# A change to a kernel

A Trainium2 kernel in raw Bass. Each change is traced through the code before it is run; then its result is given, and at the end why.

## The inputs

From the reference program:

~~~python
D_MODEL = 1024
BATCH = 1
SEQ = 256
DEPTH = 2
HEAD_DIM = 64
ROPE_THETA = 10000.0
EPS = 1e-6
Q_BLOCK = 128
A_HEADS = 4
MOBA_BLOCK = 256
MOBA_TOPK = 3
B_HEADS = 8
B_KV_HEADS = 2
WINDOW = 128
C_HEADS = 4
C_HALF = HEAD_DIM // 2
N_BRANCH = 3
D_FF = 2816
CONV_W = 3
A_W = A_HEADS * HEAD_DIM
B_QW = B_HEADS * HEAD_DIM
B_KVW = B_KV_HEADS * HEAD_DIM
C_W = C_HEADS * HEAD_DIM
IN_SIZES = (A_W, A_W, A_W, B_QW, B_KVW, B_KVW, C_W, C_W, C_W, N_BRANCH * D_MODEL)
IN_COLS = sum(IN_SIZES)
SPLIT_POINTS = tuple(np.cumsum(IN_SIZES)[:-1].tolist())
DEPTH_2 = 4
N_MIXERS = 3
RET_HEADS = 4
RET_DK = D_MODEL // RET_HEADS
RET_DV = 2 * RET_DK
RET_CHUNK = 128
GN_EPS = 1e-5
LRU_WIDTH = (5 * D_MODEL) // 4
LRU_BLOCKS = 10
LRU_BLOCK_DIM = LRU_WIDTH // LRU_BLOCKS
CONV_WIDTH = 4
LRU_C = 8.0
MLA_HEADS = 8
MLA_NOPE = 128
MLA_ROPE = 64
MLA_V = 128
MLA_Q_RANK = 384
MLA_KV_RANK = 256
ATTN_BLOCK = 128
D_FF_2 = 4 * D_MODEL
ROPE_BASE = 10000.0
LN_EPS = 1e-5
RMS_EPS = 1e-6
def setup_inputs(seed=0):
    out = dict(first_inputs(seed))
    for name, value in second_inputs(seed + 1).items():
        if name != "x":
            out[name + "_2"] = value
    return out
def setup_inputs(seed=0):
    import zlib
    import numpy as np
    out = dict(_drawn_inputs(seed))
    spreads = {}
    factors = {'qn_a': 8.0,
     'kn_a': 8.0,
     'qn_b': 8.0,
     'kn_b': 8.0,
     'sinks': 7.847,
     'qn_c': 4.759,
     'kn_c': 4.295,
     'subln': 4.365,
     'mlp_norm': 3.463,
     'conv_b': 5.791,
     'ret_gn_g_2': 8.0,
     'lru_conv_b_2': 8.0,
     'lru_b_a_2': 8.0,
     'lru_b_x_2': 8.0,
     'mla_q_norm_2': 8.0,
     'mla_kv_norm_2': 8.0,
     'mla_w_uq_2': 3.663}
    for name, (base, spread) in spreads.items():
        noise = np.random.default_rng([zlib.crc32(name.encode()), seed]).standard_normal(out[name].shape)
        drawn = base * np.exp(spread * noise) if base else spread * noise
        out[name] = __import__('jax').numpy.asarray(drawn.astype(out[name].dtype))
    for name, factor in factors.items():
        out[name] = (out[name] * factor).astype(out[name].dtype)
    return out
~~~

## The kernel

This version passes the check below. Parts that the changes do not touch are left out, as marked.

~~~python
from contextlib import ExitStack
import numpy as np
import concourse.bass as bass
from concourse import mybir
ALU = mybir.AluOpType
ACT = mybir.ActivationFunctionType
F32 = mybir.dt.float32
F32R = mybir.dt.float32r
I32 = mybir.dt.int32
AX = mybir.AxisListType.X
P = 128
S = 256
TT = S // P
D = 1024
DT = D // P
DEPTH = 2
ROWS_DMAS = 5 * DEPTH
HD = 64
EPS = 1e-6
LN_EPS = 1e-5
ALPHA = (2.0 * 4) ** 0.25
A_H, B_H, B_KV, C_H = 4, 8, 2, 4
# ... lines 23 to 34 stand in the diff
NSLOT, SLOT = 5, 2048
AHEAD = 3
NBANK = 4
# ... lines 38 to 49 left out
PF = 192
G_RET, G_LCW, G_LCB, G_BA, G_BX, G_LAM, G_QN, G_KN = 0, 32, 72, 82, 92, 102, 112, 115
G_ALL = 117
NORMS = 8
TAIL, HALVES = 3, 2
T_QA, T_KA, T_QB, T_KB, T_QC, T_KC, T_SUB = 0, 64, 128, 192, 256, 288, 320
T_SINK, T_L = 384, 392
T_ALL = 520
def shape_constants():
# ... lines 59 to 66 left out
    for dim, cc, ss in ((HD, C_CC64, C_SS64), (32, C_CC32, C_SS32)):
# ... lines 68 to 70 left out
        for t in range(TT):
            rows = slice(t * P, (t + 1) * P)
# ... lines 73 to 109 left out
def plan():
    slots, banks, tabs, his = Ring(NSLOT), Ring(NBANK), Ring(1), Ring(1)
    def rows(name, tt):
        for h in range(HALVES):
            banks.take(name, (tt, h))
            his.take(name, (tt, h))
    def bank(name, ns, hi=False):
        for n in ns:
            banks.take(name, n)
            if hi:
                his.take(name, n)
# ... lines 121 to 135 stand in the diff
                bank(f"g{L}", [n])
        gate([0, 1])
# ... lines 138 to 168 left out
        slot(f"w_p{L}", [3])
        bank(f"m{L}", range(8, 12))
# ... lines 171 to 181 stand in the diff
            slot(f"up{L}", [(n, 0), (n, 1)])
            bank(f"up{L}", [(n, 0)])
# ... lines 184 to 186 left out
            if n < 9:
                slot(f"down{L}", [n])
# ... lines 189 to 199 stand in the diff
            slot(f"w1_{n}", [s])
            bank(f"w1_{n}", [s])
# ... lines 202 to 205 left out
        for s in range(1, 16):
            his.take(f"hid{n}", s)
# ... lines 208 to 224 stand in the diff
            bank(k + "o", [2 * h, 2 * h + 1])
            for c in (16 + 2 * h, 17 + 2 * h):
# ... lines 227 to 230 left out
    def layer_norm(n):
        tabs.take("ln", n, weight=32)
    retention(0)
# ... lines 234 to 247 stand in the diff
    tabs.take("lg", 0, weight=32)
    bank("lg", range(10))
# ... lines 250 to 294 left out
def build(nc, I, out):
    slots, banks, tabs, his = plan()
    with ExitStack() as ctx:
# ... lines 298 to 302 left out
        wlo = [sb(f"slot_lo_{r}", SLOT, dt=F32R) for r in range(NSLOT)]
        whi = [sb(f"slot_hi_{r}", SLOT, dt=F32R) for r in range(NSLOT)]
        raw = [nc.alloc_sbuf_tensor_at(f"slot{r}", [P, SLOT], F32, offset=base + r * SLOT * 4) for r in range(NSLOT)]
# ... lines 306 to 310 left out
        par = sb("par", DEPTH, PF)
# ... lines 312 to 319 left out
        bank = [ctx.enter_context(nc.psum_tensor(f"bank{r}", [P, 512], F32)) for r in range(NBANK)]
        acc = ctx.enter_context(nc.psum_tensor("acc", [P, TT, D], F32))
        def area(at, *shape):
            n = int(np.prod(shape))
            a = arena[:, at:at + n]
            if len(shape) == 2:
                return a.rearrange("p (a b) -> p a b", b=shape[1])
            if len(shape) == 3:
                return a.rearrange("p (a b c) -> p a b c", b=shape[1], c=shape[2])
            return a
# ... lines 330 to 343 left out
        tmab = [area(13312 + i * 1280, TT, 640) for i in range(2)]
        sqb = area(11264, TT, 640)
        y1 = xn
# ... lines 347 to 353 stand in the diff
        rq = area(0, 8, S)
        rk = area(2048, 8, S)
        ro = area(0, TT, 2048)
        rtm = area(4096, 4, 512)
        rv = area(6144, TT, 2048)
# ... lines 359 to 376 left out
        def parts(i, at, j, jat, *shape):
# ... lines 378 to 381 left out
        hT = parts(0, 0, 0, 2048, DT, S)
# ... lines 383 to 396 left out
        bank_read = [sem(f"bank_read{r}") for r in range(NBANK)]
# ... lines 398 to 403 left out
        V = {n: sem(n) for n in names}
        block = ctx.enter_context(nc.Block())
        def full(eng, u):
            eng.wait_ge(bank_full[u.r], u.uses + 1)
# ... lines 408 to 414 left out
            def ahead(self, u):
                self.upto(u.seq + AHEAD)
        def evacuated(eng, u):
            eng.wait_ge(bank_read[u.r], u.uses + 2)
        @block.sync
        def _(sp):
            def load(u, *moves):
                sp.wait_ge(slot_free[u.r], u.uses + 1)
                for dst, src in moves:
                    sp.dma_start(dst, src).then_inc(slot_full[u.r], 16)
            def columns(w, c, n=256, k=8):
                def at(r):
# ... lines 427 to 439 stand in the diff
            sp.dma_start(ident, I["consts"][:, C_ID:C_ID + P]).then_inc(V["ident_loaded"], 16)
            gain(0, "attn_norm", 0)
# ... lines 442 to 450 stand in the diff
                        if L:
                            sp.wait_ge(V["xn_ready"], 8)
# ... lines 453 to 461 left out
                put(slots[f"w_p{L}", 1], rows(of("w_pb"), 0))
                put(slots[f"w_p{L}", 2], rows(of("w_pb"), 256))
# ... lines 464 to 473 stand in the diff
                    gain(0, "attn_norm", 1)
                for s in range(9, 12):
                    put(slots[f"down{L}", s], rows(of("w_down"), (s - 1) * 256))
            for at, n, src in ((G_RET, 32, I["ret_gn_g_2"].rearrange("n (f p) -> (n f) p", p=P)),
# ... lines 478 to 484 left out
                sp.dma_start(grow[at:at + n, :], src).then_inc(V["grows_loaded"], 16)
            def layer_norm(n):
                u = tabs["ln", n]
                sp.wait_ge(V["tab_free"], u.uses + 1)
                for k, w in enumerate(("ln_g_2", "ln_b_2")):
                    sp.dma_start(tab[:, k * D:(k + 1) * D],
                                 I[w][n // 2, n % 2, :].rearrange("(o d) -> o d", o=1).to_broadcast([P, D]))\
# ... lines 492 to 509 stand in the diff
                for c in range(16, 24):
                    put(slots[k + "w", c], columns(w, c * 256))
                for c in range(8):
                    if c == 4:
                        layer_norm(6 if n else 0)
# ... lines 515 to 521 stand in the diff
                    for o, w in ((lwa, "lru_w_a_2"), (lwx, "lru_w_x_2")):
                        sp.dma_start(o, I[w][0].rearrange("n d e -> d n e")).then_inc(V["tab_full"], 16)
# ... lines 524 to 531 left out
            def part(u, per, at, w, c, n):
# ... lines 533 to 540 left out
            for i in range(4):
                u, w = slots["muq", i], I["mla_w_uq_2"][0]
                c0, c1 = (2 * i) * (NOPE + ROPE), (2 * i + 1) * (NOPE + ROPE)
# ... lines 544 to 559 left out
        def _(pe):
            done = []
            def mm(o, w, m, start=True, stop=True, inc=None, transpose=False):
                if transpose:
                    i = nc.tensor.transpose(o, w, ident)
                else:
                    i = nc.tensor.matmul(o, w, m, start=start, stop=stop)
                if inc is not None:
                    i.then_inc(inc, 1)
                elif done:
                    i.then_inc(done.pop(0), 1)
            def product(o, ws, ms, start, stop, inc=None):
                for i, (a, b) in enumerate(((0, 0), (0, 1), (1, 0))):
                    mm(o, ws(a), ms(b), start and i == 0, stop and i == 2, inc if i == 2 else None)
            def freed(u):
                done.append(slot_free[u.r])
# ... lines 576 to 581 left out
            def arrived(u):
                pe.wait_ge(slot_lo[u.r], u.uses + 1)
# ... lines 584 to 587 left out
            def open_bank(u):
                pe.wait_ge(bank_read[u.r], u.uses + 1)
                return bank[u.r], bank_full[u.r]
# ... lines 591 to 597 left out
            def token_major(u, b):
                arrived(u)
                o, end = open_bank(b)
# ... lines 601 to 606 stand in the diff
                    pe.wait_ge(ready, count + HALVES * tt + h + 1)
                    o, end = open_bank(banks[name, (tt, h)])
                    for j in range(4):
# ... lines 610 to 616 stand in the diff
                        turned(1)
                    for i, (u, b) in enumerate(pairs):
                        if tt == 0:
                            arrived(u)
                            opened[i] = open_bank(b)
                        o, end = opened[i]
                        token_rows(u, o, tt, end if tt else None,
# ... lines 624 to 635 stand in the diff
                    for k in range(DT):
                        product(o[:, j * S:(j + 1) * S], lambda i: w[i][:, k, j * P:(j + 1) * P],
# ... lines 638 to 661 left out
            def tail(us, lhs, ready, turned):
                for tt in range(TT):
                    for i, u in enumerate(us):
                        last = i == TAIL - 1
# ... lines 666 to 672 left out
            def project(name, n, lhs, ready, turned):
                def of(c):
                    return lambda i: lhs[i][:, 2 * c:2 * c + 2, :]
# ... lines 676 to 702 left out
            def softmax_scores(name, ms, pairs):
                for m in ms:
                    o, end = open_bank(banks[name, m])
                    ab = pairs(m)
                    for tt in range(TT):
                        c0, n = tt * P, (tt + 1) * P
# ... lines 709 to 722 left out
            def ln_turned(n):
                return lambda tt: rows_turned(f"ln{n}", x, tt, V["ln_scaled"], 4 * n)
            def x_turned(tt):
                rows_turned("x0", x, tt, V["x_halves"], 0)
            for L in range(DEPTH):
# ... lines 728 to 734 stand in the diff
                    for i in range(DEPTH):
# ... lines 736 to 743 stand in the diff
                def pairs(m):
                    if m < 4:
# ... lines 746 to 756 left out
                def probs(g, js, first):
# ... lines 758 to 761 left out
                    for j in range(len(js)):
                        src = sc1[:, g % 2, j if g < 3 else 2 * j, :]
# ... lines 764 to 807 left out
                for b, (ks, cs) in enumerate((((0, 1), (0,)), ((2, 3, 4, 5), (1, 2)), ((6, 7), (3,)))):
# ... lines 809 to 822 left out
                    for c in cs:
# ... lines 824 to 863 stand in the diff
                    for i, (kt, q0, c0, nq) in enumerate(((0, 0, 0, S), (1, P, S, P))):
# ... lines 865 to 872 stand in the diff
                        o, end = open_bank(banks[k + "o", 2 * h + tt])
                        weighted(o[:, :], rsd[:, h, :], lambda kt: rv[:, kt, h * RDV:(h + 1) * RDV], tt, end)
# ... lines 875 to 878 left out
                    transposes(banks[k + "t", i], ro, 2 * i)
# ... lines 880 to 891 stand in the diff
                o, end = open_bank(banks["lg", f])
                mm(o[:, 0:S], lwa[:, f, :], lu[:, f, :])
                mm(o[:, S:2 * S], lwx[:, f, :], lu[:, f, :], inc=end)
            done.append(V["tab_free"])
            for c in range(6, 10):
                two_tiles(slots["lw", c], banks["lw", c])
# ... lines 898 to 904 stand in the diff
                product(o[:, 0:S], lambda i: w[i][:, k, P:2 * P],
                        lambda i: hT[i][:, k, :], k == 0, k == DT - 1, end if k == DT - 1 else None)
# ... lines 907 to 912 left out
            for i in range(4):
# ... lines 914 to 921 left out
                if i % 2 == 0:
                    turned, turned_end = open_bank(banks["mq", 4 + i // 2])
# ... lines 924 to 982 left out
        SP, SPA, SPE, SPZ, SPZ2, SPQ = 384, 394, 404, 414, 424, 434
        BN, MV, LVAR, LSTD, LR = 444, 480, 488, 490, 492
        C_SSQ, C_VAR, C_STD, C_R = 496, 500, 504, 508
# ... lines 986 to 988 left out
        def sm(g, k, tt=None, j=None):
# ... lines 990 to 1015 left out
        def chunk_parts(c):
            where = {0: [(qk, 0)], 1: [(qk, 256)], 2: [(v1, V1A)], 3: [(qk, 512)], 4: [(qk, 768)],
# ... lines 1018 to 1023 stand in the diff
            def copy(o, i, u, func=ACT.Copy, **kw):
                return A(o, i, func, **kw).then_inc(bank_read[u.r], 1)
            def split(u):
                act.wait_ge(slot_full[u.r], u.fills)
                A(whi[u.r][:, 0:u.cols], raw[u.r][:, 0:u.cols], ACT.Copy).then_inc(slot_hi[u.r], 1)
            weights = Splitter(split)
            for tt in range(TT):
                act.dma_start(x[:, tt, :], I["x"][0, tt * P:(tt + 1) * P, :]).then_inc(V[f"x_loaded{tt}"], 16)
            for i in range(DEPTH):
                taps = I["conv_w"][i].rearrange("j (f p) -> (j f) p", p=P)
                for dst, src in ((prows[0:8, i, 0, :], I["attn_norm"][i].rearrange("(f p) -> f p", p=P)),
# ... lines 1035 to 1038 left out
                    act.dma_start(dst, src).then_inc(V["rows_loaded"], 16)
            act.dma_start(posi[:, :], I["positions_2"].to_broadcast([P, S])).then_inc(V["pos_loaded"], 16)
            for r in range(NBANK):
                act.sem_inc(bank_read[r], 1)
            def roots_next():
                A(col(JUNK), col(LEPS), ACT.Sqrt)
            def hi_rows(name, tt):
                for h in range(HALVES):
                    u = banks[name, (tt, h)]
                    full(act, u)
                    A(hT[0][:, 4 * h:4 * h + 4, tt * P:(tt + 1) * P], bank[u.r][:, :].rearrange("p (a s) -> p a s", s=P),
                      ACT.Copy).then_inc(V["hi_out"], 1)
            def back_copies(name, keys):
# ... lines 1052 to 1058 stand in the diff
                    if n:
                        act.wait_ge(V["x_ready"], 2 * (n - 1) + tt + 1)
                    else:
                        act.wait_ge(V[f"x_loaded{tt}"], 16)
                    A(xn[:, tt, :], x[:, tt, :], ACT.Square, accum_out=col(N_SSQ + tt)).then_inc(V["x_squared"], 1)
                    act.wait_ge(V["var_ready"], 2 * n + tt + 1)
                    A(col(N_STD + tt), col(N_VAR + tt), ACT.Sqrt).then_inc(V["std_ready"], 1)
# ... lines 1066 to 1068 left out
            def exps(maxed, probs, g, count, scale, sc, sink=False):
# ... lines 1070 to 1072 left out
                for tt in range(TT):
                    c0, c1 = tt * P, (2 * tt + 1) * P
# ... lines 1075 to 1085 left out
            for L in range(DEPTH):
# ... lines 1087 to 1089 left out
                def squares(k, o, c, n, h0, nh, chunks):
                    for chunk in chunks:
                        evacuated(act, banks[f"qkv{L}", chunk])
# ... lines 1093 to 1112 stand in the diff
                    full(act, u)
                    copy(gat[:, 2 * n:2 * n + 2, :], bank[u.r][:, :].rearrange("p (a s) -> p a s", s=S), u,
                         func=ACT.Sigmoid)
                def turned(js, g):
                    for i, j in enumerate(js):
                        u = banks[f"pt{L}", j]
                        full(act, u)
                        copy(pt1[:, g % 2, i, :], bank[u.r][:, 0:MAP], u)
# ... lines 1121 to 1129 left out
                for g, (js, gs) in enumerate((((0, 1, 2, 3), (4, 5)), ((4, 5, 6, 7), (6,)), ((8, 9, 10, 11), (7,)),
# ... lines 1131 to 1133 left out
                    if g == 0:
                        act.wait_ge(V["lam_in"], L + 1)
                        A(col(LAM_E, 2), col(LAM, 2), ACT.Exp).then_inc(V["lam_exp"], 1)
# ... lines 1137 to 1182 left out
            def copies(name, k, dst, func=ACT.Copy):
                u = banks[name, k]
                full(act, u)
                copy(dst, bank[u.r][:, :].rearrange("p (a s) -> p a s", s=dst.shape[-1]), u, func=func)
            def layer_norm(n, last=False):
                roots_next()
                for tt in range(TT):
# ... lines 1190 to 1192 left out
                    A(col(LSTD + tt), col(LSSQ + tt), ACT.Sqrt, scale=1.0 / D, bias=col(LEPS)).then_inc(V["ln_std"], 1)
                    if not last:
                        hi_rows(f"ln{n}", tt)
            def mlp(n):
                w1, w2 = f"w1_{n}", f"w2_{n}"
                def step(s, n):
# ... lines 1199 to 1207 left out
                    A(hid[0][:, s % 3, :, :], hq[:, s % 3, :, :], ACT.Copy).then_inc(V["hi_out"], 1)
# ... lines 1209 to 1212 left out
            def project(name, n):
                for c in range(n - 1):
# ... lines 1215 to 1231 stand in the diff
                    A(col(LSTD, 2), col(LVAR, 2), ACT.Sqrt).then_inc(V["gn_std"], 1)
                    copies(k + "w", 16 + 2 * h, rg[:, 4 * h:4 * h + 2, :], ACT.Silu)
                    weights.ahead(slots[k + "w", 17 + 2 * h])
                    copies(k + "w", 17 + 2 * h, rg[:, 4 * h + 2:4 * h + 4, :], ACT.Silu)
                for i in range(8):
                    evacuated(act, banks[k + "t", i])
                    A(ryT[0][:, 2 * i:2 * i + 2, :], rg[:, 2 * i:2 * i + 2, :], ACT.Copy).then_inc(V["hi_out"], 1)
                project(k + "wo", 8)
            act.wait_ge(V["angles_ready"], 1)
            A(trig[:, :, :], trig[:, :, :], ACT.Sin).then_inc(V["trig_ready"], 1)
# ... lines 1242 to 1246 left out
            weights.ahead(slots["r0wo", 7])
            mlp(0)
# ... lines 1249 to 1256 stand in the diff
                    f = 2 * c + j
                    i = A(lu[:, f, :], bank[u.r][:, j * S:(j + 1) * S], ACT.Identity,
                          scale=parg[:, G_LCW + 30 + f:G_LCW + 31 + f], bias=parg[:, G_LCB + f:G_LCB + f + 1])
                i.then_inc(V["conv_scaled"], 1)
# ... lines 1261 to 1268 left out
            for g in range(2):
# ... lines 1270 to 1274 left out
                A(lr[:, fs, :], la[:, fs, :], ACT.Square).then_inc(V["lru_exp"], 1)
                weights.ahead(slots["lw", 7 + g])
            for g in range(2):
                fs = slice(5 * g, 5 * g + 5)
                act.wait_ge(V["lru_ratio"], g + 1)
                A(lth[:, fs, :], lth[:, fs, :], ACT.Sqrt).then_inc(V["lru_root"], 1)
# ... lines 1281 to 1283 left out
            for g in range(2):
                fs = slice(5 * g, 5 * g + 5)
                act.wait_ge(V["lru_product"], g + 1)
                A(lyT[0][:, fs, :], lr[:, fs, :], ACT.Copy).then_inc(V["hi_out"], 1)
# ... lines 1288 to 1302 left out
            for i, (c0, n) in enumerate(((0, QR), (QR, KVR))):
                for tt in range(TT):
                    last = A(mcsq[:, tt, c0:c0 + n], mc[:, tt, c0:c0 + n], ACT.Square, accum_out=col(C_SSQ + 2 * i + tt))
# ... lines 1306 to 1339 left out
        def _(dve):
            T, TS, TTO = nc.vector.tensor_copy, nc.vector.tensor_scalar, nc.vector.tensor_tensor
            STT, RED = nc.vector.scalar_tensor_tensor, nc.vector.tensor_reduce
# ... lines 1343 to 1424 left out
            def angles(s):
                rows, even, odd = trig[:, :, :], trig[:, 0:4:2, :], trig[:, 1:4:2, :]
# ... lines 1427 to 1451 left out
                if s == 9:
                    d()
                    TS(rows, ang, 3.1415925, -3.1415925, ALU.min, ALU.max).then_inc(V["angles_ready"], 1)
            d()
            for L in range(DEPTH):
# ... lines 1457 to 1469 left out
                    nc.vector.reciprocal(per_head(K_R, h0, nh), per_head(K_STD, h0, nh))
                    d()
# ... lines 1472 to 1478 stand in the diff
                            params_out()
                            dve.wait_ge(V["loaded"], 16)
# ... lines 1481 to 1543 left out
                def values(g, js):
                    u, nh = banks[f"y{L}", g], len(js)
                    full(dve, u)
                    c = (0, 256, 512, 768, 896)[g]
                    for tt in range(TT):
                        r = sm(g, 4, tt)
                        if g >= 3:
                            r = r.rearrange("p (h c) -> p h c", c=2)[:, :, 0]
                        last = TTO(y1[:, tt, c:c + nh * HD].rearrange("p (h n) -> p h n", n=HD),
                                   bank[u.r][:, tt * nh * HD:(tt + 1) * nh * HD].rearrange("p (h n) -> p h n", n=HD),
                                   spread(r, nh, HD), ALU.mult)
                    last.then_inc(bank_read[u.r], 1)
# ... lines 1556 to 1661 left out
            def copies(name, k, dst):
                u = banks[name, k]
                full(dve, u)
                T(dst, bank[u.r][:, :].rearrange("p (a s) -> p a s", s=dst.shape[-1])).then_inc(bank_read[u.r], 1)
# ... lines 1666 to 1741 left out
                def of(a, rows=slice(0, P)):
                    return a[rows, 0:w].rearrange("p (a s) -> p a s", s=S)
# ... lines 1744 to 1752 left out
            def retention(n):
# ... lines 1754 to 1776 left out
                for h in range(RH):
                    weights.ahead(slots[k + "w", 16 + 2 * h])
                    us = [banks[k + "o", 2 * h + tt] for tt in range(TT)]
# ... lines 1780 to 1791 left out
                    for tt, u in enumerate(us):
                        TS(ro[:, tt, h * RDV:(h + 1) * RDV], bank[u.r][:, :], col(MV + 2 * tt), col(LR + tt),
                           ALU.subtract, ALU.mult).then_inc(bank_read[u.r], 1)
# ... lines 1795 to 1801 left out
                for i in range(8):
                    u = banks[k + "t", i]
                    full(dve, u)
                    for j in range(2):
                        f = 2 * i + j
                        last = STT(out=rg[:, f, :], in0=bank[u.r][:, j * S:(j + 1) * S],
                                   scalar=parg[:, G_RET + 16 * n + f:G_RET + 16 * n + f + 1], in1=rg[:, f, :],
                                   op0=ALU.mult, op1=ALU.mult)
                    last.then_inc(bank_read[u.r], 1)
# ... lines 1811 to 1824 left out
            weights.ahead(slots["r0wo", 7])
# ... lines 1826 to 1835 stand in the diff
                        tap = G_LCW + 10 * (3 - sh) + f
                        last = STT(out=lu[:, f, sh:S], in0=bank[u.r][:, j * S:(j + 1) * S - sh],
# ... lines 1838 to 1840 left out
                last.then_inc(bank_read[u.r], 1)
# ... lines 1842 to 1956 left out
        def _(pool):
            TTO, T, TS = nc.gpsimd.tensor_tensor, nc.gpsimd.tensor_copy, nc.gpsimd.tensor_scalar
# ... lines 1959 to 2011 left out
~~~

## The check

Each version is built for the chip and then run in the instruction-level simulator with its race detector on. The run must end, and the outputs must be finite and agree with the reference within bounds. A version can fail by a data race, a semaphore race, a deadlock, NaN or inf, wrong values, a read of memory that it has not written, or a refusal by the build. The simulator fills memory that was never written with NaN and refuses most reads of bytes that still belong to an earlier tile. The race detector takes semaphore waits and drains, with what follows from them, as order. Queue order serves between TensorE's matmuls and transposes, except in the row-tile case below; on another engine it does not order a compute instruction's write after an earlier compute instruction's read, whatever the distance. It also counts as data races, when nothing orders them, two engines on one PSUM bank and 32-partition quadrant, reads included; two matmuls from different row tiles of one tiling mode into one bank and quadrant; and two Pool instructions in which different Q7 cores both read or both write the same 16 partitions, the cores being counted from each operand's start partition. A wait on an engine's compute instruction covers its earlier compute instructions. Most reads of SBUF or PSUM bytes last written under another tensor's name are refused, padding included.

## Change 1, to the kernel above

~~~diff
--- before.py
+++ after.py
@@ -23,12 +23,13 @@
 QKV = 2304
 ROPED = 1664
 QA, KA, VA, QB, KB, VB, QC, KC, VC = 0, 256, 512, 768, 1280, 1408, 1536, 1792, 2048
-CHUNKS = (6, 7, 0, 1, 3, 5, 4, 2, 8)
+PAIRS = ((6, 7), (0, 1), (3, 4), (5,), (2, 8))
 QA1, QB1, QC1, V1A, V1B, V1C = 0, 512, 1152, 0, 256, 384
 FF = 2816
 FFT = FF // P
 RH, RDK, RDV = 4, 256, 512
 LW = 1280
+LRU_ORDER = (2, 0, 1, 3, 4)
 LT = LW // P
 MH, NOPE, ROPE, MV, QR, KVR = 8, 128, 64, 128, 384, 256
 FF2 = 4096
@@ -121,15 +122,19 @@
     def slot(name, ns, cols=SLOT, dmas=1):
         for n in ns:
             slots.take(name, n, weight=16 * dmas).cols = cols
+    def head(name, weights, ns, out, keys, dmas=1):
+        rows(name, 0)
+        slot(weights, ns, dmas=dmas)
+        bank(out, [keys[0]])
+        rows(name, 1)
+        bank(out, [keys[1]])
     for L in range(DEPTH):
-        rows(f"n1{L}", 0)
-        for i, c in enumerate(CHUNKS):
-            slot(f"w_in{L}", [c])
-            bank(f"qkv{L}", [c])
-            if i == 1:
-                rows(f"n1{L}", 1)
-                if L == 0:
-                    bank("par", [0])
+        head(f"n1{L}", f"w_in{L}", PAIRS[0], f"qkv{L}", [(6, tt) for tt in range(TT)])
+        if L == 0:
+            bank("par", [0])
+        for c in PAIRS[1:]:
+            slot(f"w_in{L}", c, dmas=2 if c[-1] > c[0] + 1 else 1)
+            bank(f"qkv{L}", [(c[0], tt) for tt in range(len(c))])
         def gate(ns):
             for n in ns:
                 slot(f"w_in{L}", [9 + n])
@@ -171,11 +176,7 @@
         for f in range(4):
             his.take(f"merged{L}", f)
         slot(f"w_out{L}", range(4))
-        rows(f"n2{L}", 0)
-        for gv in range(2):
-            slot(f"up{L}", [(0, gv)])
-            bank(f"uph{L}", [gv])
-        rows(f"n2{L}", 1)
+        head(f"n2{L}", f"up{L}", [(0, i) for i in range(2)], f"uph{L}", range(TT), 2)
         bank(f"up{L}", [(0, 0)])
         his.take(f"hidb{L}", 0)
         for n in range(1, 11):
@@ -189,11 +190,7 @@
             his.take(f"hidb{L}", n)
         slot(f"down{L}", range(9, 12))
     def mlp(n):
-        rows(f"ln{2 * n}", 0)
-        for s in range(2):
-            slot(f"w1_{n}", [s])
-            bank(f"w1h_{n}", [s])
-        rows(f"ln{2 * n}", 1)
+        head(f"ln{2 * n}", f"w1_{n}", range(2), f"w1h_{n}", range(TT))
         bank(f"w1_{n}", [0])
         his.take(f"hid{n}", 0)
         for s in range(2, 16):
@@ -208,17 +205,15 @@
         slot(f"w2_{n}", range(14, 17))
     def retention(n):
         k = f"r{n}"
-        name = f"ln5" if n else "x0"
-        rows(name, 0)
-        for c in (8, 9):
+        head("ln5" if n else "x0", k + "w", (8, 9), k + "w", [(8, tt) for tt in range(TT)])
+        if n == 0:
+            bank("par", [1])
+        for c in range(8):
             slot(k + "w", [c])
             bank(k + "w", [c])
-        rows(name, 1)
-        if n == 0:
-            bank("par", [1])
-        for c in (*range(8), *range(10, 16)):
-            slot(k + "w", [c])
-            bank(k + "w", [c])
+        for c in (10, 12, 14):
+            slot(k + "w", [c, c + 1])
+            bank(k + "w", [(c, tt) for tt in range(TT)])
         tabs.take(k + "decay", 0, weight=16)
         bank(k + "s", range(4))
         for h in range(4):
@@ -234,14 +229,9 @@
     layer_norm(0)
     mlp(0)
     layer_norm(1)
-    rows("ln1", 0)
-    for c in range(2):
-        slot("lw", [c])
-        bank("lwh", [c])
-    rows("ln1", 1)
-    bank("lw", [0])
+    head("ln1", "lw", range(2), "lwh", range(TT))
     slot("lw", [2])
-    bank("lw", [2, 1])
+    bank("lw", [2, 0, 1])
     for c in (3, 4, 5):
         slot("lw", [c])
         bank("lw", [c])
@@ -347,7 +337,7 @@
         tmc = [xn[:, :, i * 512:(i + 1) * 512] for i in range(2)]
         ang = area(8192, 4, S)
         lnsq = area(10240, D)
-        back = area(10240, 2, TT, S)
+        back = area(10240, TT, 512)
         cgv = area(0, 4, 2, S)
         sgl = area(2048, 4, S)
         hq = area(4096, 3, 2, S)
@@ -427,13 +417,18 @@
                     return (raw[r][:, 0:k * n].rearrange("p (k n) -> p k n", n=n),
                             w[:, c:c + n].rearrange("(k p) n -> p k n", p=P))
                 return at
+            def half(w, c, i, n=512, to=0):
+                def at(r):
+                    return (raw[r][:, :].rearrange("p (k n) -> p k n", n=512)[:, :, to:to + n],
+                            w[i * 512:(i + 1) * 512, c:c + n].rearrange("(k p) n -> p k n", p=P))
+                return at
             def rows(w, c):
                 def at(r):
                     return (raw[r][:, :].rearrange("p (k n) -> p k n", n=D),
                             w[c:c + 2 * P, :].rearrange("(k p) n -> p k n", p=P))
                 return at
-            def put(u, what):
-                load(u, what(u.r))
+            def put(u, *what):
+                load(u, *(w(u.r) for w in what))
             def gain(half, name, L):
                 sp.dma_start(tab[:, half * D:(half + 1) * D], I[name][L:L + 1].to_broadcast([P, D]))\
                     .then_inc(V["gain_loaded"], 16)
@@ -442,9 +437,13 @@
             for L in range(DEPTH):
                 def of(name):
                     return I[name][L]
-                for i, c in enumerate((*CHUNKS, *range(9, 21))):
-                    u = slots[f"w_in{L}", c]
-                    put(u, columns(of("w_in"), c * 256))
+                parts = [(c[i], [half(of("w_in"), c[0] * 256, i)] if c[1] == c[0] + 1 else
+                          [half(of("w_in"), c[j] * 256, i, 256, j * 256) for j in range(2)])
+                         for c in PAIRS if len(c) == 2 for i in range(2)]
+                parts.insert(6, (5, [columns(of("w_in"), 5 * 256)]))
+                parts += [(c, [columns(of("w_in"), c * 256)]) for c in range(9, 21)]
+                for i, (c, what) in enumerate(parts):
+                    put(slots[f"w_in{L}", c], *what)
                     if i == 1 and L == 0:
                         sp.dma_start(con[:, P:C_ALL], I["consts"][:, P:C_ALL]).then_inc(V["loaded"], 16)
                     if i == 12:
@@ -464,10 +463,12 @@
                 put(slots[f"w_p{L}", 3], rows(of("w_pc"), 0))
                 for c in range(4):
                     put(slots[f"w_out{L}", c], rows(of("w_out"), c * 256))
-                for s in range(11):
+                for i in range(2):
+                    put(slots[f"up{L}", (0, i)], half(of("w_up"), 0, i, 256), half(of("w_up"), FF, i, 256, 256))
+                for s in range(1, 11):
                     put(slots[f"up{L}", (s, 0)], columns(of("w_up"), s * 256))
                     put(slots[f"up{L}", (s, 1)], columns(of("w_up"), FF + s * 256))
-                    if 0 < s < 9:
+                    if s < 9:
                         put(slots[f"down{L}", s], rows(of("w_down"), (s - 1) * 256))
                 if L == 0:
                     sp.wait_ge(V["xn_ready"], 4)
@@ -492,18 +493,25 @@
                         .then_inc(V["tab_full"], 16)
             def mlp(n):
                 w1, w2 = I["mlp_w1_2"][n], I["mlp_w2_2"][n]
-                put(slots[f"w1_{n}", 0], columns(w1, 0))
-                for s in range(1, 16):
+                for i in range(2):
+                    put(slots[f"w1_{n}", i], half(w1, 0, i))
+                for s in range(2, 16):
                     put(slots[f"w1_{n}", s], columns(w1, s * 256))
-                    if 1 < s < 15:
+                    if s < 15:
                         put(slots[f"w2_{n}", s - 1], rows(w2, (s - 2) * 256))
                 layer_norm(2 * n + 1)
                 for s in range(14, 17):
                     put(slots[f"w2_{n}", s], rows(w2, (s - 1) * 256))
             def retention(n):
                 k, w, wo = f"r{n}", I["ret_w_in_2"][n], I["ret_w_o_2"][n]
-                for c in (8, 9, *range(8), *range(10, 16)):
+                def values(c):
+                    for i in range(2):
+                        put(slots[k + "w", c + i], half(w, c * 256, i))
+                values(8)
+                for c in range(8):
                     put(slots[k + "w", c], columns(w, c * 256))
+                for c in (10, 12, 14):
+                    values(c)
                 u = tabs[k + "decay", 0]
                 sp.wait_ge(V["tab_free"], u.uses + 1)
                 sp.dma_start(tab[:, 0:RH * MAP], I["decay"]).then_inc(V["tab_full"], 16)
@@ -515,7 +523,9 @@
                     put(slots[k + "wo", c], rows(wo, c * 256))
             retention(0)
             mlp(0)
-            for c in range(5):
+            for i in range(2):
+                put(slots["lw", i], half(I["lru_w_in_2"][0], LW, i))
+            for c in range(2, 5):
                 put(slots["lw", c], columns(I["lru_w_in_2"][0], LW + c * 256))
                 if c == 2:
                     sp.wait_ge(V["tab_free"], tabs["lg", 0].uses + 1)
@@ -601,6 +611,18 @@
                 for tt in range(TT):
                     token_rows(u, o, tt, end if tt == TT - 1 else None)
                 freed(u)
+            def half_rows(u, o, tt, i, end=None):
+                w = [part[u.r][:, :].rearrange("p (k n) -> p k n", n=512) for part in (whi, wlo)]
+                for k in range(4):
+                    product(o[:, :], lambda a: hT[a][:, 4 * i + k, tt * P:(tt + 1) * P], lambda a: w[a][:, k, :],
+                            (i, k) == (0, 0), (i, k) == (1, 3), end if (i, k) == (1, 3) else None)
+            def token_pair(us, bs):
+                opened = [open_bank(b) for b in bs]
+                for i, u in enumerate(us):
+                    arrived(u)
+                    for tt in range(TT):
+                        half_rows(u, opened[tt][0], tt, i, opened[tt][1])
+                    freed(u)
             def rows_turned(name, src, tt, ready, count):
                 flush()
                 for h in range(HALVES):
@@ -610,7 +632,19 @@
                         f = 4 * h + j
                         mm(o[:, j * P:(j + 1) * P], src[:, tt, f * P:(f + 1) * P], None, inc=end if j == 3 else None,
                            transpose=True)
-            def head(name, turned, pairs, held=()):
+            def head(name, turned, us, bs):
+                for tt in range(TT):
+                    if tt:
+                        turned(1)
+                    o, end = open_bank(bs[tt])
+                    for i, u in enumerate(us):
+                        if tt == 0:
+                            arrived(u)
+                        evacuated(pe, banks[name, (tt, i)])
+                        half_rows(u, o, tt, i, end)
+                        if tt:
+                            freed(u)
+            def head_by_chunks(name, turned, pairs, held=()):
                 opened = {}
                 for tt in range(TT):
                     if tt:
@@ -624,12 +658,12 @@
                                    [banks[name, (tt, h)] for h in range(HALVES)] if i == 0 else ())
                         if tt and u not in held:
                             freed(u)
-            def turned_back(i, src, b):
-                evacuated(pe, src)
+            def turned_back(name, i, b):
                 o, end = open_bank(b)
-                for j in range(2):
-                    for tt in range(TT):
-                        mm(o[:, j * S + tt * P:j * S + (tt + 1) * P], back[:, i, tt, j * P:(j + 1) * P], None,
+                for tt in range(TT):
+                    evacuated(pe, banks[name, tt])
+                    for j in range(2):
+                        mm(o[:, j * S + tt * P:j * S + (tt + 1) * P], back[:, tt, i * S + j * P:i * S + (j + 1) * P], None,
                            inc=end if (j, tt) == (1, 1) else None, transpose=True)
             def feature_major(o, end, w, h):
                 for j in range(2):
@@ -728,7 +762,8 @@
                 turned = rms_turned(f"n1{L}", 2 * L)
                 if L == 0:
                     turned(0)
-                head(f"n1{L}", turned, [(slots[f"w_in{L}", c], banks[f"qkv{L}", c]) for c in CHUNKS[0:2]])
+                head(f"n1{L}", turned, [slots[f"w_in{L}", c] for c in PAIRS[0]],
+                     [banks[f"qkv{L}", (6, tt)] for tt in range(TT)])
                 if L == 0:
                     wait(V["rows_loaded"], ROWS_DMAS * 16)
                     o, end = open_bank(banks["par", 0])
@@ -736,8 +771,11 @@
                         nc.tensor.transpose(o[:, i * PF:i * PF + 64], prows[0:64, i, 0, :], ident[0:64, 0:64])
                         mm_t = nc.tensor.transpose(o[:, i * PF + 64:(i + 1) * PF], prows[:, i, 1, :], ident)
                     mm_t.then_inc(end, 1)
-                for c in CHUNKS[2:]:
-                    token_major(slots[f"w_in{L}", c], banks[f"qkv{L}", c])
+                for c in PAIRS[1:]:
+                    if len(c) == 1:
+                        token_major(slots[f"w_in{L}", c[0]], banks[f"qkv{L}", (c[0], 0)])
+                    else:
+                        token_pair([slots[f"w_in{L}", n] for n in c], [banks[f"qkv{L}", (c[0], tt)] for tt in range(TT)])
                 def gates(ns):
                     for n in ns:
                         two_tiles(slots[f"w_in{L}", 9 + n], banks[f"g{L}", n])
@@ -824,40 +862,41 @@
                         freed(slots[f"w_p{L}", c])
                 turned = rms_turned(f"n2{L}", 2 * L + 1)
                 project(f"w_out{L}", 4, mrgs, lambda c: pe.wait_ge(V["merged"], L * 4 + (c + 1)), turned)
-                head(f"n2{L}", turned, [(slots[f"up{L}", (0, gv)], banks[f"uph{L}", gv]) for gv in range(2)])
+                head(f"n2{L}", turned, [slots[f"up{L}", (0, i)] for i in range(2)], [banks[f"uph{L}", tt] for tt in range(TT)])
                 open_acc()
-                turned_back(0, banks[f"uph{L}", 0], banks[f"up{L}", (0, 0)])
+                turned_back(f"uph{L}", 0, banks[f"up{L}", (0, 0)])
                 for s in range(1, 11):
                     two_tiles(slots[f"up{L}", (s, 0)], banks[f"up{L}", (s, 0)])
                     if s == 1:
-                        turned_back(1, banks[f"uph{L}", 1], banks[f"up{L}", (0, 1)])
+                        turned_back(f"uph{L}", 1, banks[f"up{L}", (0, 1)])
                     two_tiles(slots[f"up{L}", (s, 1)], banks[f"up{L}", (s, 1)])
                     if s < 9:
                         down(f"down{L}", s, L * 11)
                 down_tail(f"down{L}", 11, L * 11, x_turned if L else rms_turned("n11", 2))
             def mlp(n, turned):
-                head(f"ln{2 * n}", ln_turned(2 * n), [(slots[f"w1_{n}", s], banks[f"w1h_{n}", s]) for s in range(2)])
+                head(f"ln{2 * n}", ln_turned(2 * n), [slots[f"w1_{n}", i] for i in range(2)],
+                     [banks[f"w1h_{n}", tt] for tt in range(TT)])
                 open_acc()
-                turned_back(0, banks[f"w1h_{n}", 0], banks[f"w1_{n}", 0])
+                turned_back(f"w1h_{n}", 0, banks[f"w1_{n}", 0])
                 for s in range(2, 16):
                     two_tiles(slots[f"w1_{n}", s], banks[f"w1_{n}", s])
                     if s == 2:
-                        turned_back(1, banks[f"w1h_{n}", 1], banks[f"w1_{n}", 1])
+                        turned_back(f"w1h_{n}", 1, banks[f"w1_{n}", 1])
                     if s < 15:
                         down(f"w2_{n}", s - 1, 22 + 16 * n)
                 down_tail(f"w2_{n}", 16, 22 + 16 * n, turned)
             def retention(n):
                 k = f"r{n}"
-                head("ln5" if n else "x0", ln_turned(5) if n else x_turned,
-                     [(slots[k + "w", c], banks[k + "w", c]) for c in (8, 9)])
+                head("ln5" if n else "x0", ln_turned(5) if n else x_turned, [slots[k + "w", c] for c in (8, 9)],
+                     [banks[k + "w", (8, tt)] for tt in range(TT)])
                 if n == 0:
                     wait(V["grows_loaded"], 8 * 16)
                     o, end = open_bank(banks["par", 1])
                     nc.tensor.transpose(o[:, 0:G_ALL], grow[0:G_ALL, :], ident[0:G_ALL, 0:G_ALL]).then_inc(end, 1)
                 for c in range(8):
                     two_tiles(slots[k + "w", c], banks[k + "w", c])
-                for c in range(10, 16):
-                    token_major(slots[k + "w", c], banks[k + "w", c])
+                for c in (10, 12, 14):
+                    token_pair([slots[k + "w", c + i] for i in range(2)], [banks[k + "w", (c, tt)] for tt in range(TT)])
                 wait(V["rot_out"], (8, 19)[n])
                 for h in range(RH):
                     o, end = open_bank(banks[k + "s", h])
@@ -865,8 +904,9 @@
                         for e in range(2):
                             mm(o[:, c0:c0 + nq], rk[:, 2 * h + e, kt * P:(kt + 1) * P],
                                rq[:, 2 * h + e, q0:q0 + nq], e == 0, e == 1, end if (i, e) == (1, 1) else None)
-                for c in range(8, 16):
-                    evacuated(pe, banks[k + "w", c])
+                for c in range(8, 16, 2):
+                    for tt in range(TT):
+                        evacuated(pe, banks[k + "w", (c, tt)])
                 for h in range(RH):
                     in_sbuf(k + "s", [h])
                     for tt in range(TT):
@@ -880,12 +920,12 @@
                 project(k + "wo", 8, ryT, lambda c: pe.wait_ge(V["ry_ready"], 8 * n + c + 1), ln_turned(6 if n else 0))
             retention(0)
             mlp(0, ln_turned(1))
-            head("ln1", ln_turned(1), [(slots["lw", c], banks["lwh", c]) for c in range(2)])
-            turned_back(0, banks["lwh", 0], banks["lw", 0])
+            head("ln1", ln_turned(1), [slots["lw", c] for c in range(2)], [banks["lwh", tt] for tt in range(TT)])
             for c in range(2, 6):
                 two_tiles(slots["lw", c], banks["lw", c])
                 if c == 2:
-                    turned_back(1, banks["lwh", 1], banks["lw", 1])
+                    for i in range(2):
+                        turned_back("lwh", i, banks["lw", i])
             pe.wait_ge(V["tab_full"], tabs["lg", 0].fills)
             for f in range(LT):
                 in_sbuf("lw", [f // 2])
@@ -898,7 +938,7 @@
             project("lwo", 5, lyT, lambda c: pe.wait_ge(V["lru_y"], 1 if c < 2 else 2), ln_turned(2))
             mlp(1, ln_turned(3))
             u = slots["mw", 2]
-            head("ln3", ln_turned(3), [(slots["mw", c], banks["mw", c]) for c in (2, 0)], held=(u,))
+            head_by_chunks("ln3", ln_turned(3), [(slots["mw", c], banks["mw", c]) for c in (2, 0)], held=(u,))
             o, end = open_bank(banks["mk", 0])
             w = wide(u.r)
             for k in range(DT):
@@ -1018,6 +1058,10 @@
                      5: [(qk, 1024), (v1, V1B)], 6: [(qk, QC1)], 7: [(qk, QC1 + 256)], 8: [(v1, V1C)]}[c]
             n = 256 // len(where)
             return [(i * n, n, o, at) for i, (o, at) in enumerate(where)]
+        def pair_parts(c):
+            (_, n, o, at), = chunk_parts(c[0])
+            (_, m, o2, at2), = chunk_parts(c[1])
+            return [(0, n + m, o, at)] if o is o2 and at2 == at + n else [(0, n, o, at), (n, m, o2, at2)]
         @block.scalar
         def _(act):
             A = nc.scalar.activation
@@ -1052,7 +1096,7 @@
                 for i, k in enumerate(keys):
                     u = banks[name, k]
                     full(act, u)
-                    copy(back[:, i, :, :], bank[u.r][:, :].rearrange("p (t n) -> p t n", t=TT), u)
+                    copy(back[:, i, :], bank[u.r][:, :], u)
             def rms_norm(name, n):
                 roots_next()
                 for tt in range(TT):
@@ -1093,20 +1137,29 @@
                     A(o, qk[:, :, c:c + n], ACT.Square).then_inc(V["qk_squared"], 1)
                     act.wait_ge(V["qk_var"], L * 3 + (k + 1))
                     A(per_head(K_STD, h0, nh), per_head(K_VAR, h0, nh), ACT.Sqrt).then_inc(V["qk_std"], 1)
-                for i, c in enumerate(CHUNKS):
-                    weights.ahead(slots[f"w_in{L}", c])
-                    if i == 2:
-                        squares(0, tmc[0][:, :, :], QC1, 512, 18, 16, (6, 7))
-                    if i == 4:
-                        squares(1, tmab[0][:, :, 0:512], QA1, 512, 0, 8, (0, 1))
-                    if i == 7:
-                        squares(2, sqb, QB1, 640, 8, 10, (3, 5, 4))
-                    u = banks[f"qkv{L}", c]
-                    full(act, u)
-                    for c0, n, o, at in chunk_parts(c):
-                        last = A(o[:, :, at:at + n], bank[u.r][:, :].rearrange("p (t n) -> p t n", t=TT)[:, :, c0:c0 + n],
-                                 ACT.Copy)
-                    last.then_inc(bank_read[u.r], 1)
+                for c in PAIRS:
+                    for i in c:
+                        weights.ahead(slots[f"w_in{L}", i])
+                        if i == 0:
+                            squares(0, tmc[0][:, :, :], QC1, 512, 18, 16, ((6, 0), (6, 1)))
+                        if i == 3:
+                            squares(1, tmab[0][:, :, 0:512], QA1, 512, 0, 8, ((0, 0), (0, 1)))
+                        if i == 2:
+                            squares(2, sqb, QB1, 640, 8, 10, ((3, 0), (3, 1), (5, 0)))
+                    if len(c) == 1:
+                        u = banks[f"qkv{L}", (c[0], 0)]
+                        full(act, u)
+                        for c0, n, o, at in chunk_parts(c[0]):
+                            last = A(o[:, :, at:at + n], bank[u.r][:, :].rearrange("p (t n) -> p t n", t=TT)[:, :, c0:c0 + n],
+                                     ACT.Copy)
+                        last.then_inc(bank_read[u.r], 1)
+                    else:
+                        for tt in range(TT):
+                            u = banks[f"qkv{L}", (c[0], tt)]
+                            full(act, u)
+                            for c0, n, o, at in pair_parts(c):
+                                last = A(o[:, tt, at:at + n], bank[u.r][:, c0:c0 + n], ACT.Copy)
+                            last.then_inc(bank_read[u.r], 1)
                 def gate(n):
                     weights.ahead(slots[f"w_in{L}", 9 + n])
                     u = banks[f"g{L}", n]
@@ -1215,17 +1268,21 @@
                     weights.ahead(slots[name, c])
             def retention(n):
                 k = f"r{n}"
+                def values(c):
+                    for tt in range(TT):
+                        copies(k + "w", (c, tt), rv[:, tt:tt + 1, (c - 8) * 256:(c - 6) * 256])
                 for c in (8, 9):
                     weights.ahead(slots[k + "w", c])
-                    copies(k + "w", c, rv[:, :, (c - 8) * 256:(c - 7) * 256])
+                values(8)
                 for c in range(8):
                     weights.ahead(slots[k + "w", c])
-                for c in range(10, 16):
-                    weights.ahead(slots[k + "w", c])
+                for c in (10, 12, 14):
+                    for i in range(2):
+                        weights.ahead(slots[k + "w", c + i])
                     if n == 0 and c == 10:
                         act.wait_ge(V["softplus_in"], 1)
                         A(col(SPE, LT), col(SPA, LT), ACT.Exp, scale=-1.0).then_inc(V["softplus_exp"], 1)
-                    copies(k + "w", c, rv[:, :, (c - 8) * 256:(c - 7) * 256])
+                    values(c)
                 for h in range(RH):
                     weights.ahead(slots[k + "w", 16 + 2 * h])
                     act.wait_ge(V["gn_var"], 4 * n + h + 1)
@@ -1249,8 +1306,8 @@
             layer_norm(1)
             weights.ahead(slots["w2_0", 16])
             back_copies("lwh", range(2))
-            for c in range(5):
-                weights.ahead(slots["lw", c])
+            for i, c in enumerate(LRU_ORDER):
+                weights.ahead(slots["lw", i])
                 u = banks["lw", c]
                 full(act, u)
                 for j in range(2):
@@ -1472,7 +1529,7 @@
                 def gates_ahead(*ns):
                     for n in ns:
                         weights.ahead(slots[f"w_in{L}", 9 + n])
-                for i, c in enumerate(CHUNKS):
+                for i, c in enumerate(c for pair in PAIRS for c in pair):
                     weights.ahead(slots[f"w_in{L}", c])
                     if i == 2:
                         if L == 0:
@@ -1826,10 +1883,10 @@
             mlp(0)
             layer_norm(1)
             weights.ahead(slots["w2_0", 16])
-            for c in range(5):
-                weights.ahead(slots["lw", c])
+            for i, c in enumerate(LRU_ORDER):
+                weights.ahead(slots["lw", i])
                 u = banks["lw", c]
-                dve.wait_ge(V["conv_scaled"], 44 + c + 1)
+                dve.wait_ge(V["conv_scaled"], 44 + i + 1)
                 for sh in (1, 2, 3):
                     for j in range(2):
                         f = 2 * c + j
~~~

### Trace

1. The diff, hunk by hunk.
 - Constants: `CHUNKS` becomes `PAIRS`; `LRU_ORDER` is added.
 - Plan: `head` takes two row banks, the slots, one output bank, two row banks, one output bank. It serves qkv, up, mlp, retention and lru. `lw` banks go 2, 0, 1.
 - `back` becomes `[TT, 512]` at 10240.
 - SP: `half` loads 512 rows of K by 512 columns; `put` takes several moves; a new order for w_in, and new slot contents in up, w1, ret and lw.
 - PE: `half_rows`, `token_pair`, a new `head`, a new `turned_back`; the old head stays as `head_by_chunks` for ln3.
 - ACT: `pair_parts`, `back_copies`, the qkv loop, retention `values`, the lru order.
 - DVE: the qkv enumeration, and `conv_scaled` waits by position.

2. Slot order for w_in. The plan gives 6,7 | 0,1 | 3,4 | 5 | 2,8. In SP the comprehension gives 6,7,0,1,3,4,2,8 and `parts.insert(6, (5, ...))` makes 6,7,0,1,3,4,5,2,8. They are equal, and 12 columns slots follow, so `i == 12` still falls at the same position. Semaphore weight: only (2,8) satisfies `c[-1] > c[0] + 1`, so weight 32. SP gives it two moves per slot, 16 each. For up, `dmas` is 2 and `put` gets two `half` items. The others that the change touches have one move. Two DMAs share one semaphore, but the plan charges their full total of 32; the partial-count hazard that the Trainium skill's DMA page describes arises only for a smaller count.

3. Slot contents. `half` fills `(k n)` with n=512, k=4, hence 2048 elements = SLOT. The source is rows `i*512..`, so local k is global tile 4i+k. `half_rows` uses `hT[a][:, 4 * i + k, ...]` with `w[a][:, k, :]`, which agrees. For (2,8), `to` is 0 and 256, and together they cover all 512 columns, so no stale bytes are read. For up, 0..255 is gate and 256..511 is value, again whole. Output is 512 fp32, one 2 KiB bank.

4. Accumulation flags. Start is at `(i, k) == (0, 0)`, and only for the first of three products. Stop and `end` come at (1,3). Does `token_pair` let one start clear another group? `opened[0]` and `opened[1]` are consecutive ring banks, hence different; the skill's PSUM page limits the clear to one bank. Closed.

5. Banks in `head`, calling the first r0: rows tt0 r0,r1; out0 r2; rows tt1 r3,r0; out1 r1. PE opens out0, multiplies, then `turned(1)` opens r3 and r0. r0 needs rows (0,0) evacuated, which `evacuated(pe, banks[name, (0, 0)])` already required. out1 on r1 needs (0,1), also required. Half i of hT is waited for by `banks[name, (tt, i)]`, exactly the feature tiles 4i..4i+3 that `hi_rows` writes. The next bank (for example par, up or lw 2) is r2, needing ACT's copy of out0, which ACT makes after its norm without needing that bank. Closed.

6. Can the ahead-splitting deadlock? Assume `upto` includes seq+3. With five slots, `ahead` of the second of a pair needs the slot before the pair freed. That free is appended to `done` and fires on the next pair's first `mm`, after two `open_bank` calls. For (0,1) at L=0: slot 7 is freed before the first mm of that pair, by the drain in the flush of `wait(V["rows_loaded"], ...)`. Its banks r3, r0 were row banks, already evacuated. par r2 needs (6,0) copied; ACT reaches it after `ahead` on 7, seq 4 at most, with no free needed. For (2,8): the banks reuse those of (0,1) and (3,0), which ACT copied before `squares(2)`. DVE at position 7 needs seq 10, i.e. seq 5 freed, which the mms for chunk 5 release. No cycle.

7. Is the position of `squares` consistent with DVE? ACT calls them at chunks 0, 3, 2; the flat positions are 2, 4, 7. The old ACT positions were 2, 4, 7 too. Chunk keys (6,*), (0,*), (3,*), (5,0) exist in the plan. `squares(0)` writes `tmc`, inside xn, after ACT waited for (6,1), which ends after every PE transpose of xn. Closed.

8. `pair_parts`: (6,7) QC1 and QC1+256 merge; (0,1) merge at 0; (3,4) merge at 512; (2,8) is v1 0 and v1 384, not adjacent, so two copies of 256. Each of these has a single part in `chunk_parts`, so the unpack holds. Copies are `[P, n]` to `[P, n]`.

9. `back`: 2*512 = 1024 elements, the same space. `turned_back` reads `back[:, tt, i*S+j*P : +P]` into `o[j*S+tt*P ...]`: feature tile j, tokens tt. It waits for both output banks. Is out0's copy now too early for `lnsq`, which shares 10240? The copy's own wait covers only tt=0. But ACT already waited in `hi_rows(name, 1)` for transposes of the scaled tt=1 rows, which follow the squares of tt=1. That closes it. The same wait covers early copies into `qk` and `rv` against PE's earlier readers.

10. Retention: slots 8,9, 0..7, 10..15 in plan, SP and PE. `rv[:, tt:tt+1, (c-8)*256:(c-6)*256]` is `[P,1,512]`, ranges 0..512 to 1536..2048. PE waits for every `(c, tt)` with c 8,10,12,14 before reading rv. ACT's `ahead` on 11 now precedes the softplus exp and needs slot 7 freed, hence banks of chunks 4 and 5 evacuated. DVE needs splits only to slot 10 when at chunk 5, and ACT has made 13. Where DVE waits for `softplus_exp` stands in left-out lines; nothing printed puts it before chunk 5.

11. Lru: plan banks 2,0,1,3,4; PE does `two_tiles` on 2, then `turned_back` 0 and 1, then 3. ACT and DVE both iterate `LRU_ORDER`, and DVE waits for `44 + i + 1`, matching ACT's increment order. `ahead(lw 0)` reaches lw 3, so slot 2 is split before bank 2 is awaited. Later PE reads use `in_sbuf` per chunk, so the order of chunks does not matter.

12. mlp and up: w1 0,1 as halves, then s from 2, with `w2` s-1 while s<15; up from 1, with `down` while s<9. Both match the plan. ln3 keeps `head_by_chunks` with its two-bank order, which the plan hunk does not alter.

13. Weighing. Layout, weights, ring order and waits agree in every printed place. The riskiest new access is ACT's copy of out0 into `back` or `rv` before PE finishes tt=1; the `full` waits in `hi_rows(name, 1)` close it. The remaining doubt lies in left-out lines, such as the softplus wait. The forecast is a pass.

Verdict before the run: it passes the check (chance of passing: 83 in 100).

### Result

The version passed the check. It also gave the right result on a Trainium2 chip.

## Why change 1 passed

A near version failed with a semaphore race:

~~~text
SemaphoreRace: Activation (I-15531) waits for semaphore $102 slot_full2 >= 32, which can be met by SP (I-87) (incremented it to 32) and also by SP (I-88) (incremented it to 48): on hardware the wait may pass after either.
~~~

From that version to this one:

~~~diff
--- before.py
+++ after.py
@@ -134,5 +134,5 @@
             bank("par", [0])
         for c in PAIRS[1:]:
-            slot(f"w_in{L}", c)
+            slot(f"w_in{L}", c, dmas=2 if c[-1] > c[0] + 1 else 1)
             bank(f"qkv{L}", [(c[0], tt) for tt in range(len(c))])
         def gate(ns):
~~~

Chunks 2 and 8 do not lie side by side in `w_in`, so SP builds each of their slots from two moves, `half(of("w_in"), c[j] * 256, i, 256, j * 256) for j in range(2)`. `load` gives every move `.then_inc(slot_full[u.r], 16)`, so such a slot earns 32. The plan must charge the same. `dmas=2 if c[-1] > c[0] + 1 else 1` does so, and it is true only for the pair (2, 8).

The near version charged 16. Counted in layer 0, the slot ring runs 6, 7, 0, 1, 3 on slots 0 to 4, then 4, 5, 2, 8 on slots 0 to 3. Slot 2 therefore holds chunk 0 (count 16) and then the first part of the pair (2, 8), whose two DMAs bring it to 32 and 48. These are likely I-87 and I-88. ACT's `act.wait_ge(slot_full[u.r], u.fills)` asked for 32, which either DMA can meet, as the message says.

The Trainium skill's DMA page supports the rule: two in-flight DMAs on one semaphore mix their per-engine increments, so an intermediate count does not show which bytes have landed. With weight 32 the wait asks for 48, which needs both DMAs. The deciding rule comes from the message and that page; the counts come from the code.

The trace in hindsight. The forecast was right. Step 2 decided it: it matched weight 32 to two moves of 16 for the pair (2, 8), the very line the near version lacks. Recounted and correct are the `insert` at index 6, the row and output banks in `head`, and the positions 2, 4 and 7 of `squares`. Step 13 named ACT's early copy of the first output bank as the riskiest access, a sound check but not where the near version broke. Step 6 assumed that `upto` includes seq + 3; step 9 leaned on left-out users of `lnsq`, and step 10 on the unseen wait for `softplus_exp`. The pass settles those doubts for this version.

To carry over. When a change splits the load of a ring slot into several DMAs on one semaphore, check for every slot that the planned weight is 16 times the number of moves actually issued, so that the wait needs all of them.
